# A change to a kernel

A Trainium2 kernel in Tile. Each change is traced through the code before it is run; then its result is given, and at the end why.

## The inputs

From the reference program:

~~~python
D_MODEL = 1024
BATCH = 1
SEQ = 256
DEPTH = 2
N_META = 16
HG_HEADS = 8
HG_DK = 128
HG_DV = D_MODEL // HG_HEADS
HG_DIM_K = HG_HEADS * HG_DK
HG_DIM_V = HG_HEADS * HG_DV
CHUNK = 16
PAD_FRONT = (-N_META) % CHUNK
CONV_DIM = D_MODEL
CONV_WIDTH = 31
D_FF = 2816
N_EXPERTS = 8
TOP_K = 2
D_FF_EXPERT = 3584
N_DENSE = (DEPTH + 1) // 2
N_MOE = DEPTH // 2
DN_ALPHA = (2 * DEPTH) ** 0.25
DN_BETA = (8 * DEPTH) ** -0.25
LN_EPS = 1e-5
RMS_EPS = 1e-6
OFF_Q = 0
OFF_F = OFF_Q + HG_DIM_K
OFF_I = OFF_F + HG_DIM_K
OFF_OG = OFF_I + HG_DIM_V
OFF_CV = OFF_OG + HG_DIM_V
OFF_CG = OFF_CV + CONV_DIM
OFF_GA = OFF_CG + CONV_DIM
OFF_GB = OFF_GA + D_MODEL
IN_COLS = OFF_GB + D_MODEL
kernel_name = "hgrn2_conformer_gated_moe_deepnorm"
~~~

The reference program's inputs, by name, type and shape:

~~~text
x: float32 [1, 256, 1024]
meta_tokens: float32 [16, 1024]
ln_in_g: float32 [1024]
ln_in_b: float32 [1024]
w_in: float32 [2, 1024, 8192]
lower_bounds: float32 [2, 1024]
hg_norm_g: float32 [2, 1024]
w_hg_out: float32 [2, 1024, 1024]
conv_w: float32 [2, 31, 1024]
conv_b: float32 [2, 1024]
conv_ln_g: float32 [2, 1024]
conv_ln_b: float32 [2, 1024]
w_conv_out: float32 [2, 1024, 1024]
w_out: float32 [2, 1024, 1024]
ln1_g: float32 [2, 1024]
ln1_b: float32 [2, 1024]
ffn_w_gate: float32 [1, 1024, 2816]
ffn_w_up: float32 [1, 1024, 2816]
ffn_w_down: float32 [1, 2816, 1024]
moe_router: float32 [1, 1024, 8]
moe_w_gate: float32 [1, 8, 1024, 3584]
moe_w_up: float32 [1, 8, 1024, 3584]
moe_w_down: float32 [1, 8, 3584, 1024]
ln2_g: float32 [2, 1024]
ln2_b: float32 [2, 1024]
~~~

## The kernel

This version passes the check below. Parts that the changes do not touch are left out, as marked.

~~~python
from contextlib import ExitStack
import concourse.bass as bass
import concourse.tile as tile
from concourse import mybir
from concourse.masks import make_identity
F32 = mybir.dt.float32
F32R = mybir.dt.float32r
I32 = mybir.dt.int32
U8 = mybir.dt.uint8
AF = mybir.ActivationFunctionType
ALU = mybir.AluOpType
AX = mybir.AxisListType
PSUM = bass.MemoryType.PSUM
P = 128
D = 1024
KB = D // P
NM = 16
S = 256
T = NM + S
NH = 8
TAPS = 31
PADL = TAPS - 1
FF = 2816
NE = 8
FFE = 3584
ALPHA = 4.0 ** 0.25
LN_EPS = 1e-5
RMS_EPS = 1e-6
G = FFE // 512
# ... lines 30 to 38 stand in the diff
PIECES = DENSE + 8 * 12 * G
MID = 3
# ... lines 41 to 49 stand in the diff
        "ln1_g", "ln1_b", "ln2_g", "ln2_b"]
def f32(ap):
    return ap.bitcast(F32)
class Halves:
    def __init__(self, tiles):
        self.t = tiles
    def blk(self, b, lo=0, hi=None):
        t = self.t[b // 4]
        return t[:, b % 4, lo:t.shape[2] if hi is None else hi]
class Priced:
    def __init__(self, eng, owner):
        self.eng, self.owner = eng, owner
# ... lines 62 to 80 left out
    def activation(self, out, in_, func, **k):
        self.need(func)
        return self.eng.activation(out, in_, func, **k)
class Trunk:
    def __init__(self, ctx, tc, I, out):
        self.ctx, self.tc, self.nc, self.I, self.out = ctx, tc, tc.nc, I, out
# ... lines 87 to 90 left out
        self.hs = pool("halves", 17)
# ... lines 92 to 102 left out
        self.A = Tables(self.nc.scalar)
    def name(self, s="t"):
        self.n += 1
        return f"{s}{self.n}"
    def half(self, n, dt=F32, nm="hs", k=4):
        return self.hs.tile([P, k, n], dt, tag="hs", name=self.name(nm))
    def wide(self, n):
        return self.hs.tile([P, 4, n], F32, tag="wide", name=self.name("wide"), bufs=2)
    def halves(self, n, dt=F32, nm="hs"):
        return Halves([self.half(n, dt, nm), self.half(n, dt, nm)])
    def tmp(self, shape, dt=F32):
        return self.tp.tile(shape, dt, tag="tmp", name=self.name("tmp"))
    def mm(self, shape=(P, 512)):
        return self.ps.tile(list(shape), F32, tag="mm", name=self.name("mm"))
    def ca(self, shape=(P, 512)):
        return self.pc.tile(list(shape), F32, tag="ca", name=self.name("ca"))
    def st(self, shape=(P, 512)):
        return self.pst.tile(list(shape), F32, tag="st", name=self.name("st"))
    def warm(self, n):
        ps = self.ca((P, P))
        for _ in range(n):
# ... lines 124 to 126 left out
    def pump(self):
        for _ in range(1 if self.fill else 2):
            if self.stream:
                try:
                    next(self.stream[0])
                except StopIteration:
                    self.stream.pop(0)
        self.t_dve = max(self.t_dve, self.t_pe - 6.0)
        while self.fill and self.t_dve < self.t_pe - 2.0:
            try:
                next(self.fill[0])
            except StopIteration:
                self.fill.pop(0)
    def drain(self):
        while self.stream:
            try:
                next(self.stream[0])
            except StopIteration:
                self.stream.pop(0)
    def finish_fill(self):
        while self.fill:
            try:
                next(self.fill[0])
            except StopIteration:
                self.fill.pop(0)
# ... lines 152 to 155 left out
    def split_half(self, hi, lo, src):
        self.A.activation(hi, src, AF.Copy, scale=0.5)
        self.V.scalar_tensor_tensor(lo, src, 0.5, f32(hi), op0=ALU.mult, op1=ALU.subtract)
    def split(self, hi, lo, src, eng=None):
        self.A.activation(hi, src, AF.Copy)
        (eng or self.V).tensor_tensor(lo, src, f32(hi), op=ALU.subtract)
    def plan(self):
        I = self.I
# ... lines 164 to 169 left out
        def both(*units):
            for a in range(0, D, 4 * P):
                for w, c0 in units:
                    piece(w, a, a + 4 * P, c0)
        def layer(l):
            wi = I["w_in"][l]
            mat = {n: (wi, i * D) for i, n in enumerate(["Q", "F", "I", "OG", "CV", "CG", "GA", "GB"])}
# ... lines 177 to 182 left out
            while order:
                if order[0] in (("CG", 0), ("CO", 0)):
                    both(at(*order.pop(0)), at(*order.pop(0)))
                else:
                    w, c = at(*order.pop(0))
                    rows(w, 0, D, c)
# ... lines 189 to 191 left out
        for j in range(1, FF // CW):
            rows(gate, 0, D, j * CW)
            rows(up, 0, D, j * CW)
# ... lines 195 to 198 left out
        self.units, self.plain = u, set()
        self.add_units(self.moe_seq([0], LANES), LANES)
# ... lines 201 to 203 left out
        self.held, self.done = {"raw": [], "whi": [], "wlo": [], "hs": [], "four": []}, 0
    def load_ahead(self, upto):
        while len(self.loaded) < min(upto, len(self.units)):
# ... lines 207 to 211 left out
            if where == "four":
                t = self.four(F32)
            else:
                pool = {"raw": self.rawp, "hs": self.hs}.get(where, self.wp)
                t = pool.tile([P, GR], F32, tag=where, name=self.name("raw"))
# ... lines 217 to 220 left out
    def place(self, i):
        live = {w: sum(j >= (self.done if j in self.plain else len(self.ready)) for j in x) for w, x in self.held.items()}
        if i in self.plain:
            for where, n in EXTRA.items():
                if i < END and live[where] < n and (where == "hs" or self.mp):
# ... lines 226 to 233 left out
    def splits(self, end):
        return sum(i not in self.plain for i in range(self.done, end)) if self.plain else 0
    def prep(self, upto):
        while len(self.ready) < min(upto, len(self.units)):
# ... lines 238 to 244 left out
            if i in self.plain:
                self.ready.append([t[:, :m].rearrange("p (k n) -> p k n", k=k)])
                continue
            if i >= self.used and self.splits(i) + max(sum(j >= self.done for j in self.held[x]) for x in ("whi", "wlo")) >= SPLIT:
# ... lines 249 to 274 left out
    def add_units(self, seq, plain=()):
        for item in seq:
            new = self.moe_units([item], plain)
            if item[1] in plain:
                self.plain.update(range(len(self.units), len(self.units) + len(new)))
            self.units += new
    def gemm(self, x, lo, n, evac, psums=None, start=True, stop=True, kmap=None, kouter=False, before=None):
# ... lines 282 to 285 left out
        ps = psums or [self.mm((P, n)) for _ in range(2)]
        its = [(i, c) for i in range(k) for c in range(2)] if kouter else [(i, c) for c in range(2) for i in range(k)]
        for j, (i, c) in enumerate(its):
# ... lines 289 to 292 left out
            first, last = start and i == 0, stop and i == k - 1
            nc.tensor.matmul(ps[c], w[i][0][:, a], xh, start=first, stop=False)
            nc.tensor.matmul(ps[c], w[i][0][:, a], xl, start=False, stop=False)
            nc.tensor.matmul(ps[c], w[i][1][:, a], xh, start=False, stop=last)
# ... lines 297 to 305 left out
    def gemm_both(self, x, n, evacs, other, before=None):
        nc = self.nc
        ps = [[f((P, n)) for _ in range(2)] for f in (self.mm, other)]
        for i in range(KB):
            if i % 4 == 0:
                w = [self.take(1) for _ in range(2)]
# ... lines 312 to 314 left out
            for part, y in ORD:
                for u in range(2):
                    for c in range(2):
                        first, last = i == 0 and (part, y) == ORD[0], i == KB - 1 and (part, y) == ORD[2]
                        nc.tensor.matmul(ps[u][c], w[u][i % 4][part][:, c * P:(c + 1) * P], (xh, xl)[y], start=first, stop=last)
# ... lines 320 to 328 left out
    def consts(self):
        nc, cp, I = self.nc, self.cp, self.I
# ... lines 331 to 333 left out
        nc.vector.memset(self.ones, 1.0 / D)
# ... lines 335 to 337 left out
    def level_bits(self):
        nc, cp = self.nc, self.cp
        a, b = [self.tmp([P, P], I32) for _ in range(2)]
        nc.gpsimd.iota(a, pattern=[[1, P]], base=0, channel_multiplier=0)
        nc.gpsimd.iota(b, pattern=[[0, P]], base=0, channel_multiplier=1)
        x = self.tmp([P, P])
# ... lines 344 to 348 left out
    def level_masks(self):
# ... lines 350 to 353 left out
        for h in (1, 2, 4, 8, 16):
            if h == 4:
                yield
            f = self.tmp([P, P])
# ... lines 358 to 360 left out
    def params(self):
        nc, cp, I = self.nc, self.cp, self.I
        first = self.tmp([2 * KB, P])
        for i, nm in enumerate(("ln_in_g", "ln_in_b")):
            nc.scalar.dma_start(first[i * KB:(i + 1) * KB], I[nm].rearrange("(b p) -> b p", p=P))
        raw = self.hs.tile([P, 5, P], F32, tag="hs", name="params")
# ... lines 367 to 386 left out
        def late():
# ... lines 388 to 390 left out
            for l, t in enumerate(taps):
# ... lines 392 to 394 left out
                self.A.activation(self.cw[l].rearrange("p j b -> p (j b)"), pt[:, :248], AF.Copy, scale=0.5)
# ... lines 396 to 400 left out
    def lower_bound(self):
# ... lines 402 to 404 left out
        t = self.tmp([P, 6, 8])
# ... lines 406 to 437 left out
    def load_tokens(self):
        nc, I = self.nc, self.I
        x, m = I["x"][0], I["meta_tokens"]
        self.xt = []
        for a, k in ((256, 16), (0, 128), (128, 128)):
            t = self.hs.tile([P, D], F32, tag="hs", name=self.name("xt"))
# ... lines 444 to 449 left out
    def input_norm(self, first):
        nc = self.nc
        (last, _, k), (t0, _, _), (t1, _, _) = self.xt
        mv = self.tok_mean(last, k)
# ... lines 454 to 459 left out
        self.A.activation(t0, t0, AF.Identity, scale=rs0, bias=nm)
        rs1 = self.rstd_col(mv1, P)
        nc.vector.tensor_scalar(last[:k], last[:k], mv[:k, 0:1], rs[:k], op0=ALU.subtract, op1=ALU.mult)
        nc.vector.tensor_scalar(t1, t1, mv1[:, 0:1], rs1, op0=ALU.subtract, op1=ALU.mult)
        self.prep(1)
        pt = self.st()
        nc.tensor.transpose(pt[:, :2 * KB], first, self.ident[:2 * KB, :2 * KB])
        gb = self.tmp([P, 2 * KB])
# ... lines 468 to 470 left out
        def block(b):
            if b == KB:
                late.pop()()
                return
            pt = self.ca((P, T))
            for t, a, k in self.xt:
                nc.tensor.transpose(pt[:, a:a + k], t[:k, b * P:(b + 1) * P], self.ident[:k, :k])
            f = self.tmp([P, T])
            g, c = gb[:, b:b + 1], gb[:, KB + b:KB + b + 1]
            nc.vector.tensor_scalar(f, pt, g, c, op0=ALU.mult, op1=ALU.add)
            self.A.activation(hi.blk(b), f, AF.Copy)
            if late:
                late.pop()()
            late.append(lambda: self.V.tensor_tensor(lo.blk(b), f, f32(hi.blk(b)), op=ALU.subtract))
        return (hi, lo), block
    def norm_sums(self, s, r, first, eng=None):
        nc = self.nc
        s1, s2 = s
        if first:
            self.A.activation(s1, r, AF.Copy)
            self.A.activation(s2, r, AF.Square)
        else:
            q = self.tmp(list(r.shape))
# ... lines 494 to 500 left out
    def rstd(self, mu, e2, n):
        v = self.tmp([P, n])
# ... lines 503 to 506 left out
        self.A.activation(v, v, AF.Ln, bias=self.eps[:, 0:1])
        self.A.activation(rs, v, AF.Exp, scale=-0.5)
# ... lines 509 to 515 left out
    def post_norm(self, r, s, g, b):
# ... lines 517 to 519 left out
        q = self.tmp([P, T])
# ... lines 521 to 527 left out
        v = self.tmp([P, T])
# ... lines 529 to 536 left out
        self.A.activation(v, v, AF.Ln, bias=self.eps[:, 0:1])
        self.A.activation(rs, v, AF.Exp, scale=-0.5)
# ... lines 539 to 541 left out
        for i in range(KB):
            t = self.tmp([P, T])
            c = self.col(b, i)
            self.V.scalar_tensor_tensor(t, r.blk(i), self.col(g, i), rs, op0=ALU.mult, op1=ALU.mult)
            if i % 2:
                self.A.activation(t, t, AF.Identity, bias=c)
                self.A.activation(hi.blk(i), t, AF.Copy)
# ... lines 549 to 555 left out
            if low and (i % 2 or i + ahead < KB):
                low.pop()()
        return hi, lo
    def residual(self, r, h, i):
        self.A.activation(r.blk(i), f32(h[0].blk(i)), AF.Copy, scale=ALPHA)
# ... lines 561 to 566 left out
    def conv(self, l, u, ready, s, t0, n, out):
        nc = self.nc
        cw = self.cw[l]
        for j in range(4):
# ... lines 571 to 573 left out
            acc = [self.st((P, n)) for _ in range(2)]
# ... lines 575 to 589 left out
        for _ in range(2):
# ... lines 591 to 597 left out
        ys = [u.blk(b, 0, n) for b in range(KB)]
        for y in ys:
            self.V.tensor_tensor(y, y, mu, op=ALU.subtract)
            yield
        for y in ys:
            self.V.tensor_tensor(y, y, rs, op=ALU.mult)
            yield
        for b, y in enumerate(ys):
            self.A.activation(y, y, AF.Silu, scale=self.col("conv_ln_g", b, l), bias=self.col("conv_ln_b", b, l))
            self.split(hi.blk(b), lo.blk(b), y, nc.gpsimd)
    def forget(self, l, j, f, k):
        def evac(i, ps):
            ff, kk = f[:, (2 * j + i) % 4, :], k[:, (2 * j + i) % 4, :]
            self.A.activation(ff, ps, AF.Sigmoid)
            self.A.activation(kk, ps, AF.Sigmoid, scale=-1.0)
            if l:
                lb, om = self.lb[:, 2 * j + i:2 * j + i + 1], self.omlb[:, 2 * j + i:2 * j + i + 1]
                self.A.activation(ff, ff, AF.Identity, scale=om, bias=lb)
                self.A.activation(kk, kk, AF.Copy, scale=om)
        return evac
    def values(self, i, ps, j):
        nc = self.nc
        a = (2 * j + i) % 4
        self.A.activation(self.vals[i], ps[:, :S], AF.Copy)
        self.A.activation(self.tail[:, a, :], ps[:, S:T], AF.Copy)
        def turn():
            pt = self.ca()
            for b in range(2):
                nc.tensor.transpose(pt[:, b * P:(b + 1) * P], self.vals[i][:, b * P:(b + 1) * P], self.ident)
            self.A.activation(self.v[:, :, 2 * j + i, :], pt[:, :S].rearrange("p (b v) -> p b v", b=2), AF.Copy)
            if a == 3:
                self.pend.append(turn_tail)
        def turn_tail():
            pt = self.ca((P, P))[:4 * NM]
            nc.tensor.transpose(pt, self.tail.rearrange("p a t -> p (a t)"), self.ident)
            self.A.activation(self.vt[:, j // 2, :], pt, AF.Copy)
        self.pend.append(turn)
    def attention(self, hf, f, k, q):
# ... lines 636 to 643 left out
        def products(h, r=1):
            b = banks[h, r] = []
            p = self.ca()
# ... lines 647 to 656 left out
            if h <= 8:
                d = self.ca((P, 2 * NM))[:4 * NM]
# ... lines 659 to 661 left out
        def keep(h, r=1):
            m, n = self.masks.get(h if r else 0), P - h if h >= 8 else P
            if h >= 32:
                for d, dst in zip(banks.pop((h, r)), (a0, a1)):
                    for s in range(0, P, 2 * h):
                        t = s // 2
                        self.A.activation(dst[s:s + h, :, s + h:s + 2 * h], d[s:s + h, :, t:t + h], AF.Copy)
                return
            for d, dst in zip(banks.pop((h, r)), (a0[:n, :, 0:P], a1[:n, :, 0:P], a2)):
# ... lines 671 to 676 left out
        def join(h):
# ... lines 678 to 683 left out
            last = lambda x: x[:, :, h - 1:h] if h <= 8 else x[:, :, :, h - 1:h]
            (fl, fr), (kl, _), (_, qr) = parts(f), parts(k), parts(q)
            fl, fr = last(fl), last(fr)
# ... lines 687 to 694 left out
        def products_128():
            p = banks[P] = self.ca((P, 4, P))
# ... lines 697 to 699 left out
        def products_256():
            p = banks[S] = self.ca((P, 2, 4, NM))
# ... lines 702 to 705 left out
        def keep_256():
            p = banks.pop(S)
            self.A.activation(a0[:, :, S:T], p[:, 0], AF.Copy)
            self.A.activation(a1[:, :, P:P + NM], p[:, 1], AF.Copy)
        hs = (1, 2, 4, 8, 16, 32, 64)
# ... lines 711 to 719 left out
        steps += [(lambda h=h: join(h // 2), lambda h=h: products(h), lambda h=h: keep(h)) for h in hs[2:]]
        steps += [(lambda: join(P // 2), products_128, lambda: self.A.activation(a0[:, :, P:S], banks.pop(P), AF.Copy)),
# ... lines 722 to 732 left out
    def heads(self, l, sog, o, t0, n):
# ... lines 734 to 736 left out
        for hd in range(NH + 1):
            if prev:
                ph, pp, sq = prev
                ms = self.ca((P, n))
                nc.tensor.matmul(ms, self.ones, sq, start=True, stop=True)
            cur = None
            if hd < NH:
                p = self.ca((P, T))
# ... lines 745 to 749 left out
            if prev:
                rs = self.tmp([P, n])
                self.A.activation(rs, ms, AF.Ln, bias=self.eps[:, 1:2], scale=float(D // P))
                self.A.activation(rs, rs, AF.Exp, scale=-0.5)
                f = self.tmp([P, n])
# ... lines 755 to 758 left out
            if cur:
                sq = self.tmp([P, n])
                self.A.activation(sq, cur[1][:, t0:T], AF.Square)
                prev = (*cur, sq)
            for _ in range(2 if cur else 1):
                yield
    def mixer(self, l, h, before=None, residual=None):
# ... lines 766 to 769 left out
        u = Halves([self.wide(T + PADL) for _ in range(2)])
# ... lines 771 to 776 left out
        sg = {}
        def gate(i, ps, j):
            sg[j, i] = self.tmp([P, T])
            self.A.activation(sg[j, i], ps, AF.Tanh, scale=0.5)
        def value(i, ps, j):
            V.scalar_tensor_tensor(u.blk(2 * j + i, PADL, T + PADL), sg.pop((j, i)), 1.0, ps, op0=ALU.add, op1=ALU.mult)
# ... lines 783 to 786 left out
        def pair(j):
            evacs = [lambda i, ps, f=f: f(i, ps, j) for f in (gate, value)]
            if j == 0:
                self.gemm_both(h, T, evacs, self.ca, before)
# ... lines 791 to 833 left out
        ge = to(ga, AF.Copy)
# ... lines 835 to 841 left out
        def merge(i, ps, j):
            b = 2 * j + i
            f = self.tmp([P, n])
# ... lines 845 to 853 left out
    def out_proj0(self, h, mx):
        r, s = Halves([self.wide(T) for _ in range(2)]), self.new_sums(T)
# ... lines 856 to 861 left out
    def ffn(self, h):
        nc, V = self.nc, self.V
        nb = FF // P
        gh = [self.half(T, F32R, "f_hi") for _ in range((nb + 3) // 4)]
        gl = [self.half(T, F32R, "f_lo") for _ in range((nb + 3) // 4)]
        hid = Halves(gh), Halves(gl)
        gs = {}
        def gate(i, ps, j):
            gs[j, i] = self.tmp([P, T])
            self.A.activation(gs[j, i], ps, AF.Silu)
        def up(i, ps, j):
            f = self.tmp([P, T])
            b = 2 * j + i
            V.tensor_tensor(f, gs.pop((j, i)), ps, op=ALU.mult)
            self.split(hid[0].blk(b), hid[1].blk(b), f)
        for j in range(FF // CW):
            evacs = [lambda i, ps, f=f, j=j: f(i, ps, j) for f in (gate, up)]
            if j == 0:
                self.gemm_both(h, T, evacs, self.ca)
# ... lines 881 to 884 left out
        r, s = Halves([self.wide(T) for _ in range(2)]), self.new_sums(T)
        for c in range(4):
# ... lines 887 to 889 left out
            for a, b in ((0, 8), (8, 16), (16, 22)):
                ps = self.gemm(hid, 0, T, (lambda i, ps, c=c: self.add_to(r, ps, 2 * c + i, s)) if b == 22 else None, psums=ps,
# ... lines 892 to 894 left out
    def bcast_rows(self, *names):
        nc = self.nc
        self.gb = {}
        for nm in names:
            t = self.four(F32)
            nc.gpsimd.dma_start(t, self.I[nm][1:2, :].to_broadcast([P, D]))
            self.gb[nm] = t
    def spread_rows(self, *names):
        nc = self.nc
        self.gb = {}
        rows = self.tmp([2 * len(names), D // 2])
        for i, nm in enumerate(names):
            self.gb[nm] = self.four(F32)
            nc.sync.dma_start(rows[2 * i:2 * i + 2], self.I[nm][1].rearrange("(c n) -> c n", c=2))
        def part(r, dst):
            ps = self.ca((P, 512))
            one = self.ident[:2 * len(names), r:r + 1].to_broadcast([2 * len(names), P])
            nc.tensor.matmul(ps, one, rows, start=True, stop=True)
            self.pend.append(lambda: self.A.activation(dst, ps, AF.Copy))
        self.tasks += [lambda r=2 * i + c, dst=self.gb[nm][:, c * 512:(c + 1) * 512]: part(r, dst)
                       for i, nm in enumerate(names) for c in range(2)]
    def router_weights(self):
        nc, cp = self.nc, self.cp
        self.rw = cp.tile([P, 2, KB, NE], F32, name="rw")
        g1 = [self.cols[:, self.colix[nm] + KB:self.colix[nm] + 2 * KB] for nm in ("ln1_g", "ln1_b")]
        for i in range(2):
            self.V.tensor_tensor(self.rw[:, i], self.rt, g1[i][:, :, None].to_broadcast([P, KB, NE]), op=ALU.mult)
        part = cp.tile([P, 2, NE], F32, name="rwp")
        for i in range(2):
            self.V.tensor_reduce(part[:, i], self.rw[:, i].rearrange("p k e -> p e k"), axis=AX.X, op=ALU.add)
        self.rsum = cp.tile([P, 2, NE], F32, name="rws")
        def total():
            ps = self.ca((P, 2, NE))
            nc.tensor.matmul(ps, self.ones, part, start=True, stop=True)
            self.A.activation(self.rsum, ps, AF.Copy, scale=float(D))
        return total
    def residual_tok(self, h, res):
        nc = self.nc
        res += [self.hs.tile([P, D], F32, tag="wide", name=self.name("res"), bufs=2) for _ in range(2)]
        for b in range(KB):
            f = self.tmp([P, S])
            nc.vector.tensor_tensor(f, f32(h[0].blk(b, NM, T)), f32(h[1].blk(b, NM, T)), op=ALU.add)
            yield
            pt = self.ca()
            for tt in range(2):
                nc.tensor.transpose(pt[:, tt * P:(tt + 1) * P], f[:, tt * P:(tt + 1) * P], self.ident)
            for tt in range(2):
                self.A.activation(res[tt][:, b * P:(b + 1) * P], pt[:, tt * P:(tt + 1) * P], AF.Copy, scale=ALPHA)
    def out_proj1(self, mx, res):
        nc = self.nc
        st = self.cp.tile([P, 2, 4, 6], F32, name="st1")
        lt = [self.st((P, NE)) for _ in range(2)]
        self.logit = self.cp.tile([P, 2, NE], F32, name="logit")
        def logits(j):
            pt = self.ca((P, 2, 2, P))
# ... lines 950 to 953 left out
            t = self.tmp([P, 2, S])
            self.A.activation(t, pt.rearrange("p i t n -> p i (t n)"), AF.Copy)
# ... lines 956 to 962 left out
        for j in range(4):
            w = self.take(2)
            ps = [self.mm((P, CW)) for _ in range(2)]
# ... lines 966 to 974 left out
            for tt in range(2):
# ... lines 976 to 985 left out
                elif late:
                    late.pop()()
# ... lines 988 to 994 left out
        self.A.activation(rs, rs, AF.Exp, scale=-0.5)
# ... lines 996 to 999 left out
        w, z = slice(0, CUT), slice(CUT, D)
# ... lines 1001 to 1007 left out
        centre(1, slice(0, D))
# ... lines 1009 to 1016 left out
        self.affine = [lambda: scale(1, slice(0, D)), lambda: (centre(0, z), scale(0, z))]
        return res
    def moe_consts(self):
        nc, cp, I = self.nc, self.cp, self.I
# ... lines 1021 to 1023 left out
        t = self.tmp([P, P])
# ... lines 1025 to 1029 left out
        self.tie = cp.tile([P, NE, NE], F32, name="tie")
        nc.gpsimd.memset(self.tie, 1.0)
        nc.gpsimd.affine_select(out=self.tie, in_=self.tie, compare_op=ALU.is_ge, fill=0.0, base=-1,
                                pattern=[[1, NE], [-1, NE]], channel_multiplier=0)
        self.rt = cp.tile([P, KB, NE], F32, name="rt")
        nc.gpsimd.dma_start(self.rt, I["moe_router"][0].rearrange("(k p) e -> p k e", p=P))
    def rank(self, out, x):
        v = self.nc.vector
        n = x.shape[1]
        sh = [P, n, NE, NE]
        gt, eq = self.tmp(sh), self.tmp(sh)
# ... lines 1041 to 1046 left out
    def route(self):
# ... lines 1048 to 1050 left out
        lg, rk, sel = self.logit, small("rk", [P, 2, NE]), small("sel", [P, 2, NE], F32R)
        self.rank(rk, lg)
        v.tensor_scalar(sel, rk, 1.5, None, op0=ALU.is_lt)
        nt, pp = self.st((P, 1, NE)), self.ca((P, 2, NE))
# ... lines 1055 to 1061 left out
        key, self.key = small("key", [P, 2, NE]), small("keyp", [P, 2, NE])
        v.scalar_tensor_tensor(key, pp, 1.0, f32(sel), op0=ALU.add, op1=ALU.mult)
        v.tensor_scalar(key, key, -1.0, None, op0=ALU.add)
        cnt = small("cnt", [P, 1, NE])
        at = small("at", [P, NE, NE])
        def sorted_by_count(out, x):
            n = x.shape[1]
            t = self.tmp([P, n, NE, NE])
            v.tensor_tensor(t, at[:, None].to_broadcast([P, n, NE, NE]), x[:, :, None, :].to_broadcast([P, n, NE, NE]),
                            op=ALU.mult)
            v.tensor_reduce(out, t, axis=AX.X, op=ALU.add)
        by, er = small("by", [P, 1, NE]), small("er", [P, 1, NE])
        ei, n = small("ei", [P, 2, NE]), small("ein", [P, 2, NE], I32)
# ... lines 1075 to 1080 left out
        def experts():
            v.tensor_tensor(at, er.to_broadcast([P, NE, NE]), self.iota[:, :NE, None].to_broadcast([P, NE, NE]), op=ALU.is_equal)
            sorted_by_count(ei[:, 0:1], self.iota[:, None, :NE])
            sorted_by_count(ei[:, 1:2], cnt)
            v.tensor_copy(n, ei)
        order = [ranks, experts, lambda: sorted_by_count(self.key, key), lambda: self.overflow(ei[:, 1])]
        exps, rest = self.gates(lg, f32(sel), sorted_by_count)
        self.exps, self.late = exps, [*order, rest]
        return key[:, :, FIRST:FIRST + 1]
    def overflow(self, count):
        v = self.nc.vector
        t = self.tmp([P, 5])
        self.over = self.cp.tile([P, 1], I32, name="over")
        for j, (p, cap) in enumerate(((0, SLIM), (1, FULL), (2, CAP), (4, SLIM), (5, THIN))):
# ... lines 1095 to 1098 left out
    def gates(self, lg, sel, sorted_by_count):
        nc, v = self.nc, self.nc.vector
        small = lambda nm, sh: self.cp.tile(sh, F32, name=nm)
        mx, ex, sm = small("mx", [P, 2]), small("ex", [P, 2, NE]), small("sm", [P, 2])
        self.gate = small("gatep", [P, 2, NE])
        def exps():
            v.tensor_reduce(mx, lg, axis=AX.X, op=ALU.max)
            v.tensor_tensor(ex, lg, mx[:, :, None].to_broadcast([P, 2, NE]), op=ALU.subtract)
            self.A.activation(ex, ex, AF.Exp)
            self.A.need(AF.Silu)
        def rest():
            v.tensor_tensor(ex, ex, sel, op=ALU.mult)
            v.tensor_reduce(sm, ex, axis=AX.X, op=ALU.add)
            v.reciprocal(sm, sm)
            v.tensor_tensor(ex, ex, sm[:, :, None].to_broadcast([P, 2, NE]), op=ALU.mult)
            sorted_by_count(self.gate, ex)
        return exps, rest
    def expert_of(self, p):
        if p == 0:
            return FIRST
        if p not in self.expert:
            self.expert[p] = self.nc.values_load(self.index[0:1, p:p + 1], engines=[mybir.EngineType.SP],
                                                 min_val=0, max_val=NE - 1)
# ... lines 1122 to 1128 stand in the diff
            e = self.expert_of(p)
            e = bass.ds(e, 1) if p else slice(e, e + 1)
            if kind == "d":
                r = c + h * P
                src = I["moe_w_down"][0, e, r:r + P, :]
            else:
                k = GR // n
                src = I["moe_w_gate" if kind == "g" else "moe_w_up"][0, e, k * h * P:k * (h + 1) * P, c:c + n]
            return src.rearrange("e (k p) n -> p (e k) n", p=P)
        units = []
        for kind, p, g in seq:
            c, n = self.groups(p, p in plain)[g]
# ... lines 1141 to 1147 stand in the diff
            items = []
            for g in range(n):
                items += [("g", p, g), ("u", p, g)]
                if g:
                    items.append(("d", p, g - 1))
            items.append(("d", p, n - 1))
            for i, item in enumerate(items):
                seq.append(item)
                for _ in range(int(SIDES[p][i]) if p in SIDES and plain else 0):
                    seq.append(extra.pop(0))
        return seq
    def one_hot(self, ps, key, width):
        n = len(ps)
        oh = self.mp.tile([P, 2, n, width], F32R, tag="oh", name=self.name("oh"), bufs=3)
        parts = [(0, FULL, 0), (FULL, width, CAP)] if width > CAP else [(0, width, 0)]
        for tt in range(2):
            for a, b, c in parts:
                sh = [P, n, b - a]
                self.nc.vector.tensor_tensor(oh[:, tt, :, a:b], self.iota[:, None, c:c + b - a].to_broadcast(sh),
                                             key[:, tt, ps[0]:ps[-1] + 1, None].to_broadcast(sh), op=ALU.is_equal)
        return oh
    def gather_slim(self, ps, key):
        nc = self.nc
        n = len(ps)
        per = min(KB, D // (n * SLIM))
        xs, box = {}, {"left": KB}
        def slice_(kk):
            def f():
                j = 2 * kk // per
                if j not in xs:
                    xs[j] = self.hs.tile([P, per, n, SLIM], F32, tag="hs", name=self.name("xg"))
                oh = box["oh"]
                pt = self.ca((P, 2, n, SLIM))
                for i in range(2):
                    k = 2 * kk + i
                    for part in range(2):
                        for tt in range(2):
                            nc.tensor.matmul(pt[:, i], self.parts[part][tt][:, k * P:(k + 1) * P], oh[:, tt],
                                             start=part == tt == 0, stop=part == tt == 1)
                def evac():
                    box["left"] -= 2
                    dst = xs[j][:, 2 * kk % per:2 * kk % per + 2]
                    if kk % 2:
                        self.A.activation(dst, pt, AF.Copy)
# ... lines 1192 to 1195 left out
        for i, p in enumerate(ps):
            self.x[p] = [lambda k, i=i, n=SLOTS[p]: xs[k // per][:, k % per, i, :n], box, i]
        self.tasks += [lambda: box.update(oh=self.one_hot(ps, key, SLIM))] + [slice_(kk) for kk in range(KB // 2)]
    def gather(self, ps, key, width, now=False):
        nc = self.nc
        n = len(ps) * width
        per = D // width
        xs, box = {}, {"left": KB}
        def tiles():
            box["oh"] = self.one_hot(ps, key, width)
            for p in ps:
                for part in range(2):
                    for j in range(KB // per):
                        xs[p, part, j] = self.hs.tile([P, per, width], F32R, tag="hs", name=self.name("xg"))
        def slice_(kk, part):
            def f():
                src, oh = self.parts[part], box["oh"]
                pt = self.ca((P, 2, len(ps), width))
                for i in range(2):
                    k = 2 * kk + i
                    for tt in range(2):
                        nc.tensor.matmul(pt[:, i], src[tt][:, k * P:(k + 1) * P], oh[:, tt], start=tt == 0, stop=tt == 1)
                def evac():
                    box["left"] -= 1
                    for i, p in enumerate(ps):
                        dst = xs[p, part, 2 * kk // per][:, 2 * kk % per:2 * kk % per + 2, :]
                        if part:
                            self.A.activation(dst, pt[:, :, i], AF.Copy)
                        else:
                            nc.vector.tensor_copy(dst, pt[:, :, i])
                self.pend.append(evac)
                if now:
                    self.flush()
            return f
        for i, p in enumerate(ps):
            self.x[p] = [[lambda k, part=part, p=p: xs[p, part, k // per][:, k % per, :] for part in range(2)], box, i]
        todo = [tiles] + [slice_(kk, part) for part in range(2) for kk in range(4)]
        if now:
            for f in todo:
                f()
        else:
            self.tasks += todo
    def gather_first(self, ht, key):
        nc = self.nc
        oh, x = self.one_hot([0], key, SLIM), self.hs.tile([P, KB, SLIM], F32, tag="hs", name=self.name("xg"))
        self.affine[1]()
        for kk in range(KB // 2):
            pt = self.ca((P, 2, SLIM))
            for i in range(2):
                k = 2 * kk + i
                for tt in (1, 0):
                    nc.tensor.matmul(pt[:, i], ht[tt][:, k * P:(k + 1) * P], f32(oh[:, tt, 0]), start=tt == 1, stop=tt == 0)
            dst = x[:, 2 * kk:2 * kk + 2]
            if kk % 2:
                self.A.activation(dst, pt, AF.Copy)
            else:
                nc.vector.tensor_copy(dst, pt)
        self.x[0] = [lambda k: x[:, k, :], {"left": 0, "oh": oh}, 0]
# ... lines 1254 to 1267 stand in the diff
                        for tt in range(2):
                            nc.tensor.matmul(pt[:, i], self.parts[part][tt][:, k * P:(k + 1) * P], oh[:, tt, 0],
                                             start=part == tt == 0, stop=part == tt == 1)
# ... lines 1271 to 1278 stand in the diff
            self.x[q] = [lambda k, q=q: xs[q][:, k, :], box, 0]
        self.tasks += [tiles] + [slice_(kk) for kk in range(4)]
    def moe_item(self, kind, p, g):
        nc = self.nc
        if kind == "d":
            if g == 0:
                self.y[p] = [[self.st((P, 512)) for _ in range(2)]]
            while (p, g) not in self.hid:
                self.flush()
                self.second()
            f, y = self.hid.pop((p, g)), self.y[p][0]
        else:
            x, bank = self.x[p][0], self.mm((P, 512))
        near = kind == "d" and p != NE - 1 and g == G - 2
        for h in range(4):
            w = self.take(1)
            if kind == "d":
                whi, wlo = w[0]
                for c in range(2):
# ... lines 1298 to 1300 left out
                    nc.tensor.matmul(y[c], f[0][:, h], wlo[:, cc], start=False, stop=h == 3 and g == G - 1)
# ... lines 1302 to 1307 left out
            if h in ((0, 2) if near else (1,)):
                self.flush()
            if near and h == 1:
                self.second()
            self.done = self.used
            self.prep(self.used + SPLIT - 1)
        if kind == "g":
            self.pend.append(lambda: self.silu(p, g, bank))
        elif kind == "u":
            self.pend.append(lambda: self.times(p, g, bank))
        elif g == G - 1:
            self.pend.append(lambda: self.finish(p))
    def plain_item(self, kind, p, g):
        nc = self.nc
        groups = self.groups(p, True)
        n = groups[g][1]
# ... lines 1324 to 1330 stand in the diff
            while any((q, g) not in self.hid for q, *_ in lanes):
# ... lines 1332 to 1339 stand in the diff
                    m = len(tile)
                    for c in range(2):
                        for i in range(h, h + most):
                            nc.tensor.matmul(y[c][tile[i % m], :], f(i), w[i - h][:, 0, c * 512:(c + 1) * 512],
                                             start=begin and i < m, stop=end and i >= n // P - m)
                if near or h == 0:
                    self.flush()
                if near and h == 0:
# ... lines 1348 to 1354 stand in the diff
            return
        banks = [self.mm((P, 512)) for _ in lanes]
        for h in range(n // P):
            w = self.take_plain()
            b = w.shape[1]
            for (q, _, tile), bank in zip(lanes, banks):
                m = n // len(tile)
                for i in range(b):
                    k = b * h + i
                    for j, t in enumerate(tile):
                        nc.tensor.matmul(bank[t, :m], self.x[q][0](k), w[:, i, j * m:(j + 1) * m], start=k == 0, stop=k == KB - 1)
            if h == n // P // 2 - 1:
                self.flush()
            self.done = self.used
            self.prep(self.used + SPLIT - 1)
        for (q, _, tile), d in zip(lanes, banks):
            f = self.silu if kind == "g" else self.times
# ... lines 1372 to 1379 stand in the diff
                    self.A.activation(w, y[c], AF.Copy)
# ... lines 1381 to 1387 stand in the diff
        self.A.activation(t, bank, AF.Silu)
        self.sg[p] = t
    def lane_tmp(self, p, plain):
# ... lines 1391 to 1397 stand in the diff
    def four(self, dt):
        return self.mp.tile([P, D], dt, tag="four", name=self.name("four"), bufs=6)
    def times(self, p, g, bank, plain=False):
        nc = self.nc
        m = bank.shape[1] // P
        f = self.lane_tmp(p, plain)[:, :m * P]
        nc.vector.tensor_tensor(f, self.sg.pop(p), bank, op=ALU.mult)
        def turn():
            pt = self.ca((P, m, P))
            for i in range(m):
                nc.tensor.transpose(pt[:, i, :], f[:, i * P:(i + 1) * P], self.ident)
            def split():
                fs = self.hs.tile([P, 2, 4, P], F32R, tag="hs", name=self.name("fs"))
                fh, fl = fs[:, 0], fs[:, 1]
# ... lines 1412 to 1418 stand in the diff
            self.pend.append(copy if plain else split)
        self.pend2.append(turn)
    def turned(self, p, oh, i, m, keep=False):
        x = f32(oh[:, :, i])
        box = []
        if oh.shape[3] == SLIM:
            n = SLOTS[p]
            t = self.tmp([P, 2, P // n, n])
            self.nc.vector.tensor_copy(t, x[:, :, None, :n].to_broadcast([P, 2, P // n, n]))
            x = t.rearrange("p t a s -> p t (a s)")
        def turn():
            box.append(self.four(F32R)[:, :m * 2 * P].rearrange("p (m t s) -> p m t s", m=m, t=2) if keep else
                       self.tmp([P, m, 2, P], F32R))
            pt = self.ca((P, m, 2, P))
            for j in range(m):
                for tt in range(2):
                    self.nc.tensor.transpose(pt[:, j, tt, :], x[:, tt, j * P:(j + 1) * P], self.ident)
            self.pend.append(lambda: self.A.activation(box[0], pt, AF.Copy))
        return box, turn
# ... lines 1438 to 1444 stand in the diff
        _, box, i = self.x[p]
# ... lines 1446 to 1452 stand in the diff
                self.split(yh[:, w], yl[:, w], y[c])
            parts.append((yh, yl))
        m = len(ys)
        if p in self.ot:
            ot, todo = self.ot.pop(p), []
        else:
            ot, turn = self.turned(p, oh, i, m)
            todo = [turn]
        def back(tt, c):
            def f():
                w = slice(c * 512, (c + 1) * 512)
                z = self.ca((P, 512))
                k = 0
                for j in range(m):
                    for part in parts[j]:
                        nc.tensor.matmul(z, ot[0][:, j, tt, :], part[:, w], start=k == 0, stop=k == 2 * m - 1)
# ... lines 1469 to 1474 left out
        self.tasks = self.tasks + work if p == 1 else work + self.tasks
# ... lines 1476 to 1479 left out
    def moe_run(self, seq, start, ahead=0, plain=()):
        for n, (kind, p, g) in enumerate(seq):
            if kind == "g" and (p, g) in start:
                start[p, g]()
            while self.x[p][1]["left"]:
                if self.pend:
                    self.flush()
                else:
                    self.tasks.pop(0)()
            (self.plain_item if p in plain else self.moe_item)(kind, p, g)
            self.second()
            for i in range(4 if n < ahead else 1):
                if self.tasks:
                    if i:
                        self.flush()
                    self.tasks.pop(0)()
                    if n < ahead:
                        self.flush()
        while self.pend or self.pend2 or self.tasks:
            self.flush()
            self.second()
            if self.tasks:
                self.tasks.pop(0)()
    def moe(self, ht):
        nc = self.nc
        self.x, self.y, self.hid, self.sg, self.tasks, self.pend2, self.acc = {}, {}, {}, {}, [], [], ht
        self.prep(self.used + SPLIT)
        key = self.route()
        seq = self.moe_seq(ORDER, LANES)
        self.gather_first(ht, key)
        hh, hl = [[self.hs.tile([P, D], F32R, tag="hs", name=self.name("hp")) for _ in range(2)] for _ in range(2)]
        for tt in (1, 0):
            self.A.activation(hh[tt], ht[tt], AF.Copy)
            nc.vector.tensor_tensor(hl[tt], ht[tt], f32(hh[tt]), op=ALU.subtract)
# ... lines 1514 to 1533 stand in the diff
            for ps, cap in (((0,), SLIM), ((0,), FULL), ((1,), FULL), ((2, 3), CAP), ((4,), SLIM), ((5, 6, 7), THIN)):
                nc.vector.tensor_scalar(key2, self.key, -float(cap), None, op0=ALU.add)
                with ExitStack() as inner:
                    for p in ps:
                        self.y_hs = (p, cap) not in ((0, SLIM), (2, CAP))
                        n = nc.values_load(self.count[0:1, p:p + 1], min_val=0, max_val=S)
                        inner.enter_context(self.tc.If(n > cap))
                        seq = self.moe_seq([p])
                        self.add_units(seq)
                        self.gather([p], key2, CAP, now=True)
                        self.moe_run(seq, {})
            self.A.need(AF.Ln)
# ... lines 1546 to 1552 left out
    def last_norm(self, r):
# ... lines 1554 to 1559 left out
        self.A.activation(rs, rs, AF.Exp, scale=-0.5)
        w, z = slice(0, CUT), slice(CUT, D)
# ... lines 1562 to 1572 left out
    def setup(self):
        for _ in range(3):
# ... lines 1575 to 1580 left out
        for _ in range(4):
            yield
        total()
    def run(self):
# ... lines 1585 to 1618 left out
        self.mp = self.ctx.enter_context(self.tc.tile_pool(name="moe", bufs=2))
# ... lines 1620 to 1630 left out
def kernel(**inputs):
# ... lines 1632 to 1636 left out
    for name in _INS:
        a = np.ascontiguousarray(inputs[name])
        arrays[f"in_{name}_dram"] = a
        aps[name] = nc.dram_tensor(f"in_{name}_dram", a.shape, mybir.dt.from_np(a.dtype), kind="ExternalInput").ap()
    out = nc.dram_tensor("out_0_dram", (1, S, D), F32, kind="ExternalOutput").ap()
# ... lines 1642 to 1645 left out
~~~

## The check

Each version is built for the chip and then run in the instruction-level simulator with its race detector on. The run must end, and the outputs must be finite and agree with the reference within bounds. A version can fail by a data race, a semaphore race, a deadlock, NaN or inf, wrong values, a read of memory that it has not written, or a refusal by the build. The simulator fills memory that was never written with NaN and refuses most reads of bytes that still belong to an earlier tile. Tile gives a tile its slot at its first write; tiles of one tag take their slots in the order in which the code first writes them, while other ready work may be reordered; a deadlock over slots is found when the kernel is built. The race detector takes semaphore waits and drains, with what follows from them, as order. Queue order serves between TensorE's matmuls and transposes, except in the row-tile case below; on another engine it does not order a compute instruction's write after an earlier compute instruction's read, whatever the distance. It also counts as data races, when nothing orders them, two engines on one PSUM bank and 32-partition quadrant, reads included; two matmuls from different row tiles of one tiling mode into one bank and quadrant; and two Pool instructions in which different Q7 cores both read or both write the same 16 partitions, the cores being counted from each operand's start partition. A wait on an engine's compute instruction covers its earlier compute instructions. Most reads of SBUF or PSUM bytes last written under another tensor's name are refused, padding included.

## Change 1, to the kernel above

~~~diff
--- before.py
+++ after.py
@@ -30,9 +30,9 @@
 CW, CAP, SLIM, GR = 256, 128, 64, 1024
 FULL, SECOND = CAP + SLIM, "second"
 THIN = 32
-LANES = {0: ((0, SLIM),), 1: ((1, CAP), (SECOND, SLIM)), 4: ((4, SLIM),), 5: ((5, THIN),), 6: ((6, THIN),), 7: ((7, THIN),)}
+LANES = {0: ((0, SLIM),), 1: ((1, CAP), (SECOND, SLIM)), 3: ((3, CAP),), 4: ((4, SLIM),), 5: ((5, THIN),), 6: ((6, THIN),), 7: ((7, THIN),)}
 SLOTS = {q: n for lanes in LANES.values() for q, n in lanes}
-SIDE = 1
+SIDE = (3, 1)
 GROUPS = [(0, 1024), (1024, 1024), (2048, 1024), (3072, 512)]
 RAW, SPLIT, DENSE = 6, 6, 244
 END, EXTRA = DENSE + 30, {"hs": 8, "four": 4}
@@ -41,9 +41,9 @@
 BP = (2, 3, 3, 4)
 ORD = (0, 0), (0, 1), (1, 0)
 FIRST = NE - 1
-ORDER = [0, 2, 3, 4, 5, 6, 7]
-SIDES = {4: "001000100010", 5: "011010101011", 6: "011010101011", 7: "010101010000"}
-G23, GSL, GW = (0, 1), (2, 3), (3, 1)
+ORDER = [0, 2, 4, 5, 6, 7]
+SIDES = {4: "111101110111", 5: "112111121111", 6: "111111111110", 7: "111111100000"}
+G2, GSL, G3, GW = (0, 1), (2, 3), (2, 5), (5, 0)
 CUT = 768
 WARM = 22, 4, 11, 14, 13
 VECS = ["lower_bounds", "hg_norm_g", "conv_b", "conv_ln_g", "conv_ln_b",
@@ -1122,7 +1122,7 @@
         return self.expert[p]
     @staticmethod
     def groups(p, plain):
-        return GROUPS if plain and p != SIDE else [(c, 512) for c in range(0, FFE, 512)]
+        return GROUPS if plain and p not in SIDE else [(c, 512) for c in range(0, FFE, 512)]
     def moe_units(self, seq, plain=()):
         I = self.I
         def piece(kind, p, c, n, h):
@@ -1141,7 +1141,7 @@
             units += [lambda a=(kind, p, c, n, h): piece(*a) for h in range(n // P)]
         return units
     def moe_seq(self, positions, plain=()):
-        extra = [(kind, SIDE, g) for g in range(G) for kind in "gud"]
+        extra = [(kind, p, g) for p in SIDE for g in range(G) for kind in "gud"]
         seq = []
         for p in positions:
             n = len(self.groups(p, p in plain))
@@ -1254,14 +1254,15 @@
     def gather_lanes(self, p, key):
         nc = self.nc
         xs, box = {}, {"left": KB}
+        width = len(LANES[p]) * CAP
         def tiles():
-            box["oh"] = self.one_hot([p], key, 2 * CAP)
+            box["oh"] = self.one_hot([p], key, width)
             for q, n in LANES[p]:
                 xs[q] = self.hs.tile([P, KB, n], F32, tag="hs", name=self.name("xg"))
         def slice_(kk):
             def f():
                 oh = box["oh"]
-                pt = self.ca((P, 2, 2 * CAP))
+                pt = self.ca((P, 2, width))
                 for i in range(2):
                     k = 2 * kk + i
                     for part in range(2):
@@ -1271,8 +1272,12 @@
                 def evac():
                     box["left"] -= 2
                     b = slice(2 * kk, 2 * kk + 2)
-                    self.A.activation(xs[p][:, b], pt[:, :, :CAP], AF.Copy)
-                    nc.vector.tensor_copy(xs[SECOND][:, b], pt[:, :, CAP:FULL])
+                    if width == CAP and kk % 2:
+                        nc.vector.tensor_copy(xs[p][:, b], pt)
+                    else:
+                        self.A.activation(xs[p][:, b], pt[:, :, :CAP], AF.Copy)
+                    if width > CAP:
+                        nc.vector.tensor_copy(xs[SECOND][:, b], pt[:, :, CAP:FULL])
                 self.pend.append(evac)
             return f
         for q, n in LANES[p]:
@@ -1324,7 +1329,7 @@
         lanes = [(q, s, [slice(i, i + s) for i in range(0, P, s)]) for q, s in LANES[p]]
         most = max(len(tile) for *_, tile in lanes)
         if kind == "d":
-            if p == SIDE:
+            if p in SIDE:
                 self.y[p] = [[f((P, 512)) for _ in range(2)] for f, _ in zip((self.ca, self.mm), lanes)]
             elif g == 0:
                 self.y[p] = [[self.st((P, 512)) for _ in range(2)]]
@@ -1332,8 +1337,8 @@
                 self.flush()
                 self.second()
             last = len(groups) - 1
-            hid, begin, end = [self.hid.pop((q, g)) for q, *_ in lanes], p == SIDE or g == 0, p == SIDE or g == last
-            near = p != SIDE and p != NE - 1 and g == last - 1
+            hid, begin, end = [self.hid.pop((q, g)) for q, *_ in lanes], p in SIDE or g == 0, p in SIDE or g == last
+            near = p not in SIDE and p != NE - 1 and g == last - 1
             for h in range(0, n // P, most):
                 w = [self.take_plain() for _ in range(most)]
                 for (_, _, tile), f, y in zip(lanes, hid, self.y[p]):
@@ -1348,7 +1353,7 @@
                     self.second()
                 self.done = self.used
                 self.prep(self.used + SPLIT - 1)
-            if p == SIDE:
+            if p in SIDE:
                 self.pend.append(lambda: self.gain(p, g, self.y[p]))
             elif g == last:
                 self.pend.append(lambda: self.finish(p))
@@ -1372,8 +1377,8 @@
             self.pend.append(lambda f=f, a=(q, g, d[:, :n // len(tile)]): f(*a, True))
     def gain(self, p, g, ys):
         if g == 0:
-            self.sum = [self.four(F32) for _ in ys]
-        for s, y in zip(self.sum, ys):
+            self.sum[p] = [self.four(F32) for _ in ys]
+        for s, y in zip(self.sum[p], ys):
             for c in range(2):
                 w = s[:, c * 512:(c + 1) * 512]
                 if g == 0:
@@ -1381,7 +1386,7 @@
                 else:
                     self.nc.vector.tensor_tensor(w, w, y[c], op=ALU.add)
         if g == G - 1:
-            self.y[p] = [[s[:, c * 512:(c + 1) * 512] for c in range(2)] for s in self.sum]
+            self.y[p] = [[s[:, c * 512:(c + 1) * 512] for c in range(2)] for s in self.sum.pop(p)]
             self.finish(p)
     def silu(self, p, g, bank, plain=False):
         t = self.lane_tmp(p, plain)[:, :bank.shape[1]]
@@ -1391,7 +1396,7 @@
         if p == SECOND:
             t, self.shared = self.shared, None
             return t[:, 512:]
-        if p != 1 or not plain:
+        if p not in SIDE or not plain:
             return self.tmp([P, 512])
         self.shared = self.four(F32)
         return self.shared[:, :512]
@@ -1412,7 +1417,7 @@
                 self.split(fh, fl, pt)
                 self.hid[p, g] = fh, fl
             def copy():
-                fs = self.tmp([P, m, P]) if p in LANES and p != SIDE else self.hs.tile([P, m, P], F32, tag="hs", name=self.name("fs"))
+                fs = self.tmp([P, m, P]) if p in LANES and p not in SIDE + (SECOND,) else self.hs.tile([P, m, P], F32, tag="hs", name=self.name("fs"))
                 self.A.activation(fs, pt, AF.Copy)
                 n = SLOTS[p]
                 self.hid[p, g] = lambda h: fs[:, h % m, h // m * n:(h // m + 1) * n]
@@ -1438,7 +1443,7 @@
     def turn_ahead(self, p):
         _, box, i = self.x[p]
         self.ot[p], turn = self.turned(p, box["oh"], i, 1, True)
-        self.tasks.append(turn)
+        self.tasks.insert(0, turn)
     def finish(self, p):
         nc = self.nc
         ys = self.y.pop(p)
@@ -1446,7 +1451,7 @@
         oh = box["oh"]
         parts = []
         for y in ys:
-            yh, yl = [self.hs.tile([P, D], F32R, tag="hs", name=self.name("ys")) if self.y_hs or len(ys) == 2 else self.four(F32R)
+            yh, yl = [self.hs.tile([P, D], F32R, tag="hs", name=self.name("ys")) if self.y_hs or p in SIDE else self.four(F32R)
                       for _ in range(2)]
             for c in range(2):
                 w = slice(c * 512, (c + 1) * 512)
@@ -1514,20 +1519,21 @@
         self.exps()
         self.parts = hh, hl
         self.tasks += [lambda tt=tt: self.A.activation(ht[tt], ht[tt], AF.Copy, scale=ALPHA) for tt in range(2)]
-        self.ot, self.y_hs = {}, False
+        self.ot, self.sum, self.y_hs = {}, {}, False
         self.done = self.used
         self.add_units(seq[len(self.moe_seq([0], LANES)):], LANES)
         self.tasks += self.late
-        self.moe_run(seq, {G23: lambda: self.gather([2, 3], self.key, CAP),
+        self.moe_run(seq, {G2: lambda: self.gather([2], self.key, CAP),
                            GSL: lambda: self.gather_slim(range(4, NE), self.key),
-                           GW: lambda: self.gather_lanes(SIDE, self.key),
+                           G3: lambda: self.gather_lanes(3, self.key),
+                           GW: lambda: self.gather_lanes(1, self.key),
                            (7, 1): lambda: self.spread_rows("ln2_g", "ln2_b"),
-                           (7, 2): lambda: self.turn_ahead(7)}, 2, LANES)
+                           (7, 3): lambda: self.turn_ahead(7)}, 2, LANES)
         self.A.need(AF.Ln)
         self.last_stats(ht)
     def moe_rest(self, ht):
         nc = self.nc
-        self.sum, self.sg, self.x, self.y = None, {}, {}, {}
+        self.sum, self.sg, self.x, self.y = {}, {}, {}, {}
         over = nc.values_load(self.over[0:1, 0:1], min_val=0, max_val=S)
         with self.tc.If(over > 0):
             key2 = self.cp.tile([P, 2, NE], F32, name="key2")
~~~

### Trace

1. The hunks, in order.
- Constants: `LANES` gains `3: ((3, CAP),)`; `SIDE = (3, 1)`; `ORDER` drops 3; new `SIDES`; `G23` becomes `G2`, `G3` is added and `GW` moves to (5,0).
- `groups` and `moe_seq`: membership tests, and 42 side items instead of 21.
- `gather_lanes`: one-hot and PSUM tile are `width` wide, with evacuation split by `kk` (tags "oh", "hs", "ca").
- `plain_item`: `p in SIDE`; y banks come from `ca`, plus `mm` for a second lane.
- `gain`: `self.sum` becomes a dict (tag "four").
- `lane_tmp`, `times.copy`: lane 3 uses "four" and "hs".
- `turn_ahead`: insert at the front. `finish`: yh/yl of side experts in "hs".
- `moe`, `moe_rest`: start table, `self.sum` initialisation.

2. Does `extra.pop(0)` run out, or leave items behind? `extra` holds 2·7·3 = 42. The digit sums are 10 ("111101110111"), 14, 11 and 7, again 42. Each plain position has 4 groups, hence 12 items, matching the 12 digits. Both lists are consumed exactly.

3. Placement by hand. Position 4 takes g0 u0 d0 g1 u1 d1 g2 u2 d2 g3 of expert 3. Position 5 takes u3 d3 (g4 u4) d4 g5 u5 d5 (g6 u6) d6, then g0 u0 d0 of 1. Position 6 takes g1 to u4 of 1. Position 7 takes d4 g5 u5 d5 g6 u6 d6 after its first seven items. Each side `d` has another item between it and its `u`, and `while any((q, g) not in self.hid ...)` flushes what remains. The keys `(p, g)` in `hid` and `p` in `sg` keep experts apart.

4. Is `self.x[3]` present when g3_0 runs? `G3` = (2,5) occurs in position 2, which is not plain and has 7 groups; the call fills `self.x[q]`. Its tasks are one `tiles` and four slices; each evacuation does `box["left"] -= 2`, 8 to 0, and `while self.x[p][1]["left"]` forces them before use. For 1, (5,0) precedes its first item at index 9 of position 5. Both close.

5. `gather_lanes(3)`: `width` = 1·128. pt is [P,2,128] fp32, 1 KiB, one bank. Each matmul writes `pt[:, i]`, [128,128], from `oh[:, tt, 0]`, [P,128]. Group i=0 ends before i=1 starts in that bank, so the second clear of written bits loses no open sum. kk=0: ScalarE copies `pt[:, :, :CAP]` to blocks 0-1; kk=1: VectorE copies `pt` to blocks 2-3; kk=3: VectorE, blocks 6-7. All eight blocks are written before a read. For expert 1, `width` is 256 and both branches remain as they were, `SECOND` included. `gather([2], ...)` has a 128-column F32R moving operand, a shape `moe_rest` already builds with `gather([p], key2, CAP)`.

6. Lane arithmetic for 3. `tile` = [slice(0,128)], m = 512, b = 2, so k = 2h+i covers 0..7 over h = 0..3, start at 0 and stop at 7. In `d`, `most` = 1, h = 0..3; begin and end are both true, so start falls at i=0 and stop at i=3. `fs[:, h % 4, 0:128]` follows from `SLOTS[3]` = 128. Weights: 4 pieces per item, 84 per expert, the same 12·G that `PIECES` counts.

7. `gain`: `self.sum[3]` is created at g=0, copied at g=0, added for g = 1..6, then popped into `finish(3)`. The two experts have separate keys, and a `d` of the same expert follows only after the next item's flush, so `self.y[p]` read late is still the right pair of banks.

8. `lane_tmp`: for 3 the shared tile is only used in `[:, :512]`; no line reads its second half. For 1, `silu(1)` and `silu(SECOND)` are appended back to back, so `self.shared` passes from one to the other. Leftover `self.shared` from 3 is overwritten before SECOND asks.

9. Tag "oh", 3 slots, five tiles: 0, 2, slim, 3, 1. Tile 3 takes the slot of 0, last read by the `tensor_copy` in `finish(0)`, earlier in code. Tile 1 takes that of 2, last read by the turn of `finish(2)`, put at the front of the tasks long before (5,0) is consumed. Afterwards slim, 3 and 1 fill exactly three slots and no sixth tile appears in `moe_run`.

10. Tag "hs", 17 slots. Parts 4, slim x 2, x3 1, x1 and SECOND 2, fs of 3 up to 1, y of 3 2, fs of 1 2: 14. At the end: 4+2+2+2 and four y tiles of 1 give 14. Early on, `gather([2])` takes 2 instead of 4.

11. Tag "four", 6 slots: can it lock? In position 7 sum[1] holds 2 and needs later shared tiles to finish. `finish(6)` writes yh/yl at the flush in g7_0; its tasks are turn and four `back`, popped after g7_0, d1_4, u7_0, g1_5, g7_1. `spread_rows` parts pop after those, so gb is first written at u7_1 or later. Then sum 2, gb 2, silu and times tiles 2: six, exactly full. times(1) needs its silu tile plus one new, which fits; the turn frees it without another "four". ot[7] is requested at g7_3, index 8; d1_6 came after index 6, and the flush in d7_1 runs `gain(1, 6)` and `finish(1)`, freeing sum[1]. Then gb 2, ot 1, y7 2: five. A tight count, but it holds.

12. `turn_ahead(7)` at (7,3): could `back` read `ot[0]` before the box is filled? `finish(7)` places its work in front of the queue, behind which an appended turn could be stranded by the tasks of `finish(1)`. `self.tasks.insert(0, turn)` makes it the first pop after g7_3, three items ahead of d7_3. Closed.

13. PSUM: y of 3 takes two `ca` banks. A turn or `z` may want more before `gain` appears in code, but their evacuations are appended to `pend` after `gain`, and `gain` needs no later `ca` tile, so it can be scheduled while those wait. The bank counts are in left-out lines. ScalarE and VectorE reading one bank in the two-lane evacuation are ordered by tile tracking; the Trainium skill's PSUM page makes concurrent reads there an error.

14. `moe_rest`: `plain` is empty, so `lane_tmp` falls to `tmp`, `moe_seq([p])` adds no sides, and cap (2,3) at CAP equals lane 3's 128 slots. `p in SIDE` picks "hs", which `y_hs` already chose for (1,FULL) and (3,CAP). `self.sum = {}` is unused there.

15. Weighing: no printed line breaks order, shape or coverage. The riskiest access is the "four" tag in position 7 at six of six, closed by the front-queued `work + self.tasks` and by `finish(1)` preceding (7,3). The remaining doubt is the unseen `tmp` and PSUM counts. The forecast is a pass.

Verdict before the run: it passes the check (chance of passing: 82 in 100).

### Result

The version passed the check.

## Why change 1 passed

A near version deadlocked:

~~~text
DeadlockException: Deadlock detected!
Tile four2691_15554 (needed by I-15555, InstTensorTensor from kernel.py::1409) is waiting for a slot of tag 'four' of pool 'moe' (bufs=6); all of that tag's slots are held by four2349_13983, four2350_13984, four2601_15154, four2602_15156, four2672_15461, four2678_15490.
Tile raw2708_15614 (needed by I-15615, InstDMACopy from kernel.py::219) is waiting for a slot of tag 'raw' of pool 'raw' (bufs=6); all of that tag's slots are held by raw2671_15455, raw2673_15464, raw2682_15502, raw2684_15513, raw2695_15575, raw2696_15581.
If the tiles on a line above must be live at the same time, raise bufs= for their tag or give some of them another tag.
[cut]
~~~

From that version to this one:

~~~diff
--- before.py
+++ after.py
@@ -1444,5 +1444,5 @@
         _, box, i = self.x[p]
         self.ot[p], turn = self.turned(p, box["oh"], i, 1, True)
-        self.tasks.append(turn)
+        self.tasks.insert(0, turn)
     def finish(self, p):
         nc = self.nc
@@ -1529,5 +1529,5 @@
                            GW: lambda: self.gather_lanes(1, self.key),
                            (7, 1): lambda: self.spread_rows("ln2_g", "ln2_b"),
-                           (7, 2): lambda: self.turn_ahead(7)}, 2, LANES)
+                           (7, 3): lambda: self.turn_ahead(7)}, 2, LANES)
         self.A.need(AF.Ln)
         self.last_stats(ht)
~~~

The tight place is tag `four`, six slots, in position 7. `sum[1]` holds two until `finish(1)`. `spread_rows` takes two for the `gb` rows. Each `g1`/`u1` pair needs a silu tile and a times tile. That is six of six, so `ot[7]` must come later.

Here `(7, 3): lambda: self.turn_ahead(7)` acts at g7_3. d1_6 runs after u7_2, and the flush in d7_1 then runs `gain(1, 6)` and `finish(1)`, so the two sum slots come free first.

The near version asked at `(7, 2)`. Its message fits: four2349 and four2350 are likely `sum[1]`, four2601 and four2602 likely the `gb` rows, and four2672 and four2678 likely the silu tile and `ot[7]`. four2691, wanted by an InstTensorTensor, is likely the tile of `times(1)`. The sum slots cannot be freed before `times(1)` has run: a cycle. The waiting raw2708 load is likely a consequence.

`self.tasks.insert(0, turn)` is the companion: at (7, 3) an appended turn would stand behind the tasks of `finish(1)`, and `work + self.tasks` could then put `finish(7)`'s `back` before it, with `ot[0]` still unfilled (not run). The rule, slots of one tag held until their last use, comes from the code and the message.

On a chip. No chip run of this version is shown, and a pass in the simulator leaves that open.

The trace in hindsight. The forecast was right. Step 11 decided it: six `four` slots full with sum, `gb`, silu and times, and `ot[7]` only after `finish(1)`. A seventh live tile is what the near version's message shows. Step 12 gave the reason for `insert(0, turn)`.



The counts hold on recounting: digit sums 10, 14, 11 and 7 give 42; 84 pieces per expert; both `hs` sums give 14. Step 13 rested on left-out bank counts and a guess about scheduling, and step 11's four `back` tasks on partly left-out lines. The pass settles the open `tmp` and PSUM doubts for the build and simulator only.

To carry over. When a change makes a tile live early in a full tag, list every holder of that tag at its first write, and check that an accumulator still waiting for new tiles of the tag has been released. When the request is moved later, check also that its queued task still runs before its first reader.
